# A change to a kernel

A Trainium2 kernel in Tile. Each change is traced through the code before it is run; then its result is given, and at the end why.

## The inputs

From the reference program:

~~~python
D_MODEL = 2048
BATCH = 1
SEQ = 256
DEPTH = 2
HEAD_DIM = 64
RWKV_HEADS = 16
NSA_HEADS = 16
D_RWKV = RWKV_HEADS * HEAD_DIM
D_NSA = NSA_HEADS * HEAD_DIM
D_MIX = D_RWKV + D_NSA
DECAY_LORA = 96
AAA_LORA = 96
MV_LORA = 64
GATE_LORA = 256
GN_EPS = 64e-5
NSA_KV_HEADS = 4
NSA_KV = NSA_KV_HEADS * HEAD_DIM
CMP_BLOCK = 32
CMP_STRIDE = 16
CMP_HIDDEN = 256
SEL_BLOCK = 64
N_SELECT = 8
WINDOW = 512
Q_BLOCK = 128
ROPE_THETA = 10000.0
NEG = -1e30
FORCE = 1e4
D_FF = 4 * D_MODEL
LN_EPS = 1e-5
DN_ALPHA = (2 * DEPTH) ** 0.25
DN_BETA = (8 * DEPTH) ** -0.25
RWKV_COLS = 3 * D_RWKV + DECAY_LORA + AAA_LORA + GATE_LORA
NSA_COLS = D_NSA + 6 * NSA_KV + 3 * NSA_HEADS
IN_COLS = RWKV_COLS + NSA_COLS
kernel_name = "hymba_rwkv7_nsa_deepnorm_adaln"
_drawn_inputs = setup_inputs
def setup_inputs(seed: int = 0) -> dict:
    key = jax.random.key(seed)
    keys = iter(jax.random.split(key, 40))
    nrm = lambda shape, s: jax.random.normal(next(keys), shape, jnp.float32) * s
    unif = lambda shape, lo, hi: jax.random.uniform(next(keys), shape, jnp.float32, lo, hi)
    L, D = DEPTH, D_MODEL
    return {
        "x": nrm((BATCH, SEQ, D), 1.0),
        "c": nrm((BATCH, D), 1.0),
        "w_ada": nrm((L, D, 6 * D), 0.2 * D ** -0.5),
        "b_ada": nrm((L, 6 * D), 0.02),
        "w_in": nrm((L, D, IN_COLS), D ** -0.5),
        "rwkv_mu": unif((L, RWKV_COLS), 0.0, 1.0),
        "rwkv_w0": unif((L, D_RWKV), -6.5, -1.5),
        "rwkv_w2": nrm((L, DECAY_LORA, D_RWKV), 0.5 * DECAY_LORA ** -0.5),
        "rwkv_a0": nrm((L, D_RWKV), 0.1),
        "rwkv_a2": nrm((L, AAA_LORA, D_RWKV), 0.5 * AAA_LORA ** -0.5),
        "rwkv_g2": nrm((L, GATE_LORA, D_RWKV), GATE_LORA ** -0.5),
        "rwkv_k_k": 0.85 + nrm((L, D_RWKV), 0.05),
        "rwkv_k_a": 1.0 + nrm((L, D_RWKV), 0.05),
        "rwkv_r_k": nrm((L, RWKV_HEADS, HEAD_DIM), 0.1),
        "rwkv_lnx_g": 1.0 + nrm((L, D_RWKV), 0.05),
        "rwkv_lnx_b": nrm((L, D_RWKV), 0.02),
        "rwkv_v0": nrm((L - 1, D_RWKV), 0.1),
        "rwkv_v1": nrm((L - 1, D_RWKV, MV_LORA), D_RWKV ** -0.5),
        "rwkv_v2": nrm((L - 1, MV_LORA, D_RWKV), 0.5 * MV_LORA ** -0.5),
        "nsa_cmp_pos": nrm((L, 2, CMP_BLOCK, HEAD_DIM), 0.1),
        "nsa_cmp_w1": nrm((L, 2, CMP_BLOCK * HEAD_DIM, CMP_HIDDEN), (CMP_BLOCK * HEAD_DIM) ** -0.5),
        "nsa_cmp_w2": nrm((L, 2, CMP_HIDDEN, HEAD_DIM), CMP_HIDDEN ** -0.5),
        "w_out": nrm((L, D_MIX, D), DN_BETA * D_MIX ** -0.5),
        "ln1_g": 1.0 + nrm((L, D), 0.05),
        "ln1_b": nrm((L, D), 0.02),
        "mlp_w1": nrm((L, D, D_FF), D ** -0.5),
        "mlp_w2": nrm((L, D_FF, D), DN_BETA * D_FF ** -0.5),
        "ln2_g": 1.0 + nrm((L, D), 0.05),
        "ln2_b": nrm((L, D), 0.02),
    }
def setup_inputs(seed=0):
    import zlib
    import numpy as np
    out = dict(_drawn_inputs(seed))
    spreads = {}
    factors = {'rwkv_w2': 8.0,
     'rwkv_a0': 6.341,
     'rwkv_k_k': 6.233,
     'rwkv_k_a': 5.112,
     'rwkv_lnx_g': 5.844,
     'rwkv_lnx_b': 8.0,
     'rwkv_v0': 8.0,
     'nsa_cmp_pos': 5.565}
    for name, (base, spread) in spreads.items():
        noise = np.random.default_rng([zlib.crc32(name.encode()), seed]).standard_normal(out[name].shape)
        drawn = base * np.exp(spread * noise) if base else spread * noise
        out[name] = __import__('jax').numpy.asarray(drawn.astype(out[name].dtype))
    for name, factor in factors.items():
        out[name] = (out[name] * factor).astype(out[name].dtype)
    return out
~~~

## The kernel

This version passes the check below. Parts that the changes do not touch are left out, as marked.

~~~python
import math
from contextlib import ExitStack
import numpy as np
import concourse.bacc as bacc
import concourse.bass as bass
import concourse.tile as tile
from concourse import mybir
from concourse.bass_utils import run_bass_kernel_spmd
FT = mybir.dt.float32
FR = mybir.dt.float32r
I32 = mybir.dt.int32
AF = mybir.ActivationFunctionType
OP = mybir.AluOpType
PSUM = bass.MemoryType.PSUM
D, T, NL, FF = 2048, 256, 2, 8192
ALPHA = float((2 * NL) ** 0.25)
LN_EPS, GN_EPS = 1e-5, 64e-5
NEG = -1e30
NC_CMP = 15
LAM = -0.5 * math.exp(-0.5)
PAIRS = [(4 * (2 * (j // 4)) + j % 4, 4 * (2 * (j // 4) + 1) + j % 4) for j in range(8)]
# ... lines 22 to 24 left out
    VOFF[_n] = (_o, _w)
    _o += _w
# ... lines 27 to 33 stand in the diff
NCST = _o
def constants():
    f = np.float32
    c = np.zeros((128, NCST), f)
    def put(n, v):
        o, w = COFF[n]
        c[:, o:o + w] = v
# ... lines 41 to 52 left out
    inv = f(10000.0) ** (-np.arange(32, dtype=f) / f(32))
    ang = np.arange(T, dtype=f)[:, None] * inv[None]
    put("cos", np.tile(np.cos(ang).T, (4, 1)))
# ... lines 56 to 62 stand in the diff
    ok = (16 * np.arange(16)[None, None] + 31 <= tt) & (np.arange(16) < NC_CMP)[None, None]
    put("cadd", np.where(ok, f(0), f(NEG)).reshape(128, 32))
    put("cmul", ok.astype(f).reshape(128, 32))
# ... lines 66 to 70 left out
def lay_out(a):
    f = np.float32
    a = {k: np.asarray(v) for k, v in a.items()}
    out = {"xT": np.ascontiguousarray(a["x"][0].T.reshape(16, 128, T).transpose(1, 0, 2)), "c": a["c"].reshape(1, D)}
    out["wada"] = np.ascontiguousarray(a["w_ada"].transpose(0, 2, 1)).reshape(NL, 96, 128, D)
# ... lines 76 to 81 stand in the diff
    gate0 = NB + 1536
    gcols = [gate0 + h * 3 + b for j in range(8) for h in PAIRS[j] for b in range(3)]
    order = cols[0] + gcols[:32] + cols[1] + gcols[32:] + [-1] * 16 + list(range(3264, 3520))
    order += list(range(2048, 3072))
    rk = lambda p: list(range(p * 128, p * 128 + 128)) + list(range(1024 + p * 128, 1024 + p * 128 + 128))
# ... lines 87 to 103 left out
    win = [kout(w[..., :1024], 1), np.concatenate([kout(w[:1, :, 1024:1536], 2), normal(w[1:, :, 1024:1536])], 0),
           normal(w[..., 1536:3584]), kout(w[..., 3584:4096], 2), normal(w[..., 4096:])]
    out["win"] = np.concatenate(win, 1)
    rows = list(range(1024)) + [1024 + h * 64 + d for j in range(8) for h in PAIRS[j] for d in range(64)]
# ... lines 108 to 115 left out
    def put(n, v, l=slice(None)):
        o, wd = VOFF[n]
        vec[l, :, o:o + wd] = v
# ... lines 119 to 129 left out
    wa2 = np.stack([a["rwkv_w2"].reshape(NL, 96, 8, 128), a["rwkv_a2"].reshape(NL, 96, 8, 128)], 3)
# ... lines 131 to 139 left out
def tile_trunk(tc, ap, outT, dbg=None):
    nc = tc.nc
    V, A, G, PE, SY = nc.vector, nc.scalar, nc.gpsimd, nc.tensor, nc.sync
    with ExitStack() as ctx:
# ... lines 144 to 151 stand in the diff
                dbg["_sz"][tag] = max(dbg["_sz"].get(tag, 0), int(np.prod(shape[1:])) * 4 * BUFS.get(tag, 1))
# ... lines 153 to 164 stand in the diff
        ident = cs("ident")
        Dt = st("Dt", [128, 32, 32])
# ... lines 167 to 174 left out
        def split(hi_src, lo_src=None):
            hi, lo = slab(FR, "hi"), slab(FR, "lo")
            A.copy(hi, hi_src)
            V.tensor_sub(lo, lo_src if lo_src is not None else hi_src, hi.bitcast(FT))
            return hi, lo
        def unit(src):
            wf = st("wf", [128, 1024])
            SY.dma_start(wf, src)
            wh, wl = st("wh", [128, 1024], FR), st("wl", [128, 1024], FR)
# ... lines 184 to 192 left out
        def block(src, u0, xs, evict):
            acc = accb([128, T])
            for u in range(2):
                wh, wl = unit(src[u0 + u])
                for k in range(8):
                    s = slice(k * 128, k * 128 + 128)
                    mm3(acc, (wh[:, s], wl[:, s]), xs[u * 8 + k], u + k == 0, u * 8 + k == 15)
# ... lines 200 to 208 stand in the diff
                wh, wl = unit(src[u0 + kt])
                for b in range(8):
                    s = slice(b * 128, b * 128 + 128)
                    mm3(accs[b // 2][:, b % 2], (wh[:, s], wl[:, s]), xs(kt), kt == 0 and b % 2 == 0, kt == 15)
                if wide and kt % 2 == 1:
                    wh, wl = unit(src[u0 + 16 + kt // 2])
# ... lines 215 to 221 left out
        def rsqrt(y, v, t):
            V.tensor_scalar(y.bitcast(I32), v.bitcast(I32), -0.5, 1597463007.0, op0=OP.mult, op1=OP.add)
            for _ in range(3):
# ... lines 225 to 247 stand in the diff
        vecs, mods = [], []
        for l in range(NL):
            v = st(f"vec{l}", [128, NV])
            SY.dma_start(v, ap["vec"][l])
            vecs.append(v)
            mods.append((st(f"mod{l}", [128, 96]), st(f"modh{l}", [128, 96])))
        def vc(l, n, i=None, w=1):
# ... lines 255 to 268 stand in the diff
            dst = (half if h == 0 else mod)[:, b:b + 1]
            V.tensor_tensor_reduce(wa, wa, cb, 0.5, init, OP.mult, OP.add, dst)
# ... lines 271 to 301 stand in the diff
            V.tensor_scalar(one_sc[:, ks], md(0, "sc_m")[:, ks], 1.0, None, op0=OP.add)
            for kt in (2 * g, 2 * g + 1):
                x = st("BK", [128, T], name="xin")
                SY.dma_start(x, ap["xT"][:, kt])
                hi, lo, h = slab(FR, "hhi"), slab(FR, "hlo"), st("sh", [128, T + 1], name="h")
# ... lines 307 to 310 left out
        for l in range(NL):
# ... lines 312 to 317 left out
            win = ap["win"][l]
# ... lines 319 to 323 left out
            lora, vT, rkt = {}, [None] * 8, {}
            def ev0(b, acc):
                t = st(f"lx{b}", [128, T]) if b < 4 else slab(name="vT") if b < 12 else st("rk", [128, T])
                shifted(acc, b, t)
                if b < 4:
                    lora[b] = t
                elif b < 12:
                    vT[b - 4] = t
                else:
                    rkt[b - 12] = t
            if l == 0:
                kouter(win, 0, lambda kt: hs[kt], ev0, first)
            else:
# ... lines 337 to 343 stand in the diff
            gates = st("gates", [128, 2, 64])
            A.activation(gates, gp_, AF.Tanh, scale=0.5)
            V.tensor_scalar(gates, gates, 0.5, 0.5, op0=OP.mult, op1=OP.add)
            A.activation(lora[0][0:96], lora[0][0:96], AF.Tanh)
            for b in (2, 3):
# ... lines 349 to 368 stand in the diff
                    V.tensor_mul(vf, vf, th)
                    V.tensor_add(vT[p], vT[p], vf)
            for p in range(8):
                SY.dma_start(v_d[l][:, p], vT[p])
            mix = [None] * 16
# ... lines 374 to 388 stand in the diff
                G.tensor_copy(H["PC"][:, p], P[:, :, 64])
                ta = st("a5", [128, T])
# ... lines 391 to 397 stand in the diff
                V.tensor_scalar(kp, ta, hka[:, pi:pi + 1], omka[:, pi:pi + 1], op0=OP.mult, op1=OP.add)
                V.tensor_mul(kp, kp, k)
                bk = st("a9", [128, 4, 3, 64])
# ... lines 401 to 405 left out
                V.scalar_tensor_tensor(sq, r, vc(l, "rk", pi), kp, op0=OP.mult, op1=OP.mult)
                for h in range(2):
                    me, ot = slice(h * 64, h * 64 + 64), slice(64 - h * 64, 128 - h * 64)
                    ur, tm = st("UR", [128, 4, 128]), st("TM", [128, 4, 128])
                    H["UR"][p][h], H["TM"][p][h] = ur, tm
# ... lines 411 to 417 stand in the diff
                    V.tensor_mul(ur[ot], mt[ot], rm[ot, None, :].to_broadcast([64, 4, 128]))
                    V.tensor_mul(tm[me, :, 64:128], mt[me, :, 64:128], rm[me, None, 64:128].to_broadcast([64, 4, 64]))
                    for q in range(2):
                        r0 = h * 64 + q * 32
# ... lines 422 to 455 stand in the diff
                        r0 = h * 64 + q * 32
# ... lines 457 to 473 stand in the diff
                    for p in range(4):
                        A.mul(H["TM"][p][h][q0:q0 + 32, :, 32:64], xp[q0:q0 + 32, p], -1.0)
            def rwkv_c(H):
                SV = H["SV"]
                og = H["og"] = [slab(name="og") for _ in range(4)]
                Sc = st("Sc", [128, 4, 64])
                G.memset(Sc, 0.0)
# ... lines 481 to 493 stand in the diff
                    ZV = [st(f"ZV", [128, 4, 64]) for _ in range(2)]
                    for h in range(2):
                        me, ot = slice(h * 64, h * 64 + 64), slice(64 - h * 64, 128 - h * 64)
                        G.tensor_copy(ZV[h][ot], SV[h][ot, :, c])
                        if h == 0:
                            A.mul(ZV[h][me], zp[me], -1.0)
# ... lines 500 to 506 stand in the diff
                        t = st("Us", [128, 4, 64], name="snew")
                        V.tensor_add(t, sp, Sc)
                        pc = H["PC"][:, :, c:c + 1].to_broadcast([128, 4, 64])
                        for h in range(2):
# ... lines 511 to 517 stand in the diff
                            mm(o, SV[h][:, p, c], H["UR"][p][h][:, c, 64:128], True, False)
# ... lines 519 to 568 stand in the diff
                for gp in range(2):
                    t = slab(name="cin")
# ... lines 571 to 576 stand in the diff
            SY.dma_start(cw2, ap["cw2"][l].rearrange("p (a b c) -> p a b c", a=2, b=2))
# ... lines 578 to 600 stand in the diff
                    for j in range(4):
                        for b in range(2):
                            mm(hid[:, b, 0:60], w[:, j, b * 128:b * 128 + 128], kcp[:, 4 * q + j].rearrange("p g c -> p (g c)"),
# ... lines 604 to 607 left out
                V.tensor_scalar(y, y, 0.044715, 1.0, op0=OP.mult, op1=OP.add)
                V.tensor_mul(y, y, x)
# ... lines 610 to 623 stand in the diff
                            mm(o, x[:, b, g * NC_CMP:(g + 1) * NC_CMP], cw2[:, 1, b], b == 0, b == 1)
                    for h in range(2):
                        A.mul(vcb[h * 32:h * 32 + NC_CMP, :, h * 64:h * 64 + 64], vp[h * 32:h * 32 + NC_CMP], 0.5)
            Kd = [[None] * 2 for _ in range(2)]
            for br in range(2):
                for gp in range(2):
                    t = slab(name="Kd")
# ... lines 631 to 636 stand in the diff
                for k in range(2):
                    xh, xl = hs[2 * q + k]
                    s = slice(k * 512, k * 512 + 512)
                    for i in range(2):
                        c = slice(i * 128, i * 128 + 128)
# ... lines 642 to 647 stand in the diff
                Vt.append([slab(name="Vt") for _ in range(2)])
                for a in range(2):
                    A.copy(Vt[i][a], va[i][:, a * T:a * T + T])
            def attend(j, q):
                gp = j // 4
                pc = st("pc", [128, 2, 2, 32])
# ... lines 654 to 665 stand in the diff
                A.activation(pv, pv, AF.Exp, scale=0.125)
                s4 = sm.rearrange("p (a b) -> p a b", a=2)
                V.tensor_reduce(s4, pv, axis=mybir.AxisListType.X, op=OP.add)
                V.reciprocal(sm, sm)
                gj = gates[:, :, j * 6:j * 6 + 6].rearrange("p a (h b) -> p a h b", b=3)
                V.tensor_mul(s4, s4, gj[:, :, :, 0])
# ... lines 672 to 692 stand in the diff
                        V.tensor_scalar(m, m, -0.125, None, op0=OP.mult)
                        A.activation(P[:, 0:128], P[:, 0:128], AF.Exp, bias=m[:, 0:1], scale=0.125, accum_out=z[:, 0:1])
                        A.activation(P[:, 128:384], P[:, 128:384], AF.Exp, bias=m[:, 1:2], scale=0.125, accum_out=z[:, 1:2])
                        V.reciprocal(z, z)
# ... lines 697 to 703 stand in the diff
                        (A.copy if h == 0 else V.tensor_copy)(pts, pt)
                        g = gp * 2 + h
                        mm(o[rows, 0:T], Vt[0][br][:, g * 64:g * 64 + 64], pts[:, 0:256], False, False)
# ... lines 707 to 719 stand in the diff
                    if f"mixh{l}" in dbg:
                        SY.dma_start(dbg[f"mixh{l}"][:, j], mix[j][0].bitcast(FT))
                        SY.dma_start(dbg[f"mixl{l}"][:, j], mix[j][1].bitcast(FT))
# ... lines 723 to 729 stand in the diff
                else:
                    A.activation(x, d, AF.Square)
                    V.tensor_add(N["sq"], N["sq"], x)
            def norm_add(N, t):
                m = len(N["t"])
                N["t"].append(t)
                if m == 1:
                    N["s0"] = st("a1", [128, T], name="s0")
                    V.tensor_add(N["s0"], N["t"][0], t)
# ... lines 739 to 745 stand in the diff
                    for x in N["t"]:
                        V.tensor_sub(x, x, N["m0"])
                        add_sq(N, x)
                elif m >= 8:
# ... lines 750 to 753 left out
                    else:
# ... lines 755 to 777 stand in the diff
                fl = lambda x: x.rearrange("p a b -> p (a b)")
                for m in range(16):
                    d = N["t"][m]
                    V.tensor_mul(d, d, fl(AB[:, 0]))
                    V.tensor_sub(d, d, fl(AB[:, 1]))
# ... lines 783 to 789 stand in the diff
                V.tensor_add(dvv[:, 1], dvv[:, 1], sh)
                V.tensor_scalar(dvv[:, 2], g, ALPHA, None, op0=OP.mult)
                V.tensor_scalar(dvv[:, 3], b, ALPHA, None, op0=OP.mult)
                return dvv
            def modulated(m, xn, dv4, hs):
                hi, lo, h = slab(FR, "hhi"), slab(FR, "hlo"), st("sh", [128, T + 1], name="h")
# ... lines 796 to 818 left out
            hs = []
# ... lines 820 to 840 left out
            for g in range(4):
                hid = [None] * 16
                def ev_hid(b, acc):
                    t = st("sh", [128, T + 1], name="relu2")
                    A.activation(t[:, :T], acc, AF.Relu)
                    hi, lo = (st("S" if b >= 4 else "BK", [128, T], FR, n) for n in ("hi", "lo"))
# ... lines 847 to 873 left out
            if l == 0:
# ... lines 875 to 877 left out
                hs = []
# ... lines 879 to 898 left out
~~~

## The check

Each version is built for the chip and then run in the instruction-level simulator with its race detector on. The run must end, and the outputs must be finite and agree with the reference within bounds. A version can fail by a data race, a semaphore race, a deadlock, NaN or inf, wrong values, a read of memory that it has not written, or a refusal by the build. The simulator fills memory that was never written with NaN and refuses most reads of bytes that still belong to an earlier tile. Tile gives a tile its slot at its first write; tiles of one tag take their slots in the order in which the code first writes them, while other ready work may be reordered; a deadlock over slots is found when the kernel is built.

## Change 1, to the kernel above

~~~diff
--- before.py
+++ after.py
@@ -27,7 +27,7 @@
 NV = _o
 COFF, _o = {}, 0
 for _n, _w in (("ident", 128), ("o1024", 128), ("bones", 128), ("cent", 128), ("rot", 128), ("cos", 256), ("sin", 256),
-               ("rmask", 128), ("smask", 256), ("amask", 256), ("cadd", 32), ("cmul", 32), ("hind", 2), ("hind64", 2),
+               ("rmask", 128), ("one", 1), ("amask", 256), ("cadd", 32), ("cmul", 32), ("hind", 2), ("hind64", 2),
                ("o2048", 1)):
     COFF[_n] = (_o, _w)
     _o += _w
@@ -56,7 +56,7 @@
     put("sin", np.tile(np.sin(ang).T, (4, 1)))
     s, t = p[:, None] % 64, p[None] % 64
     put("rmask", np.where(p[None] < 64, s < t, s <= t).astype(f))
-    put("smask", np.tile((np.arange(T) % 64 != 0).astype(f), (128, 1)))
+    put("one", f(1))
     diag = np.where(p[None] <= p[:, None], f(0), f(NEG))
     put("amask", np.concatenate([np.zeros((128, 128), f), diag], 1))
     tt = p[:, None, None] + 128 * np.arange(2)[None, :, None]
@@ -76,6 +76,8 @@
     w = a["w_ada"][0]
     sel = np.array([i for g in range(8) for o in (0, D) for i in range(o + 256 * g, o + 256 * g + 256)])
     out["wad0"] = w[:, sel].reshape(8, 2, 128, 8, 512).transpose(3, 0, 2, 1, 4).reshape(64, 128, 1024)
+    sel = np.array([i for g in range(12) for i in range(4096 + 512 * g, 4096 + 512 * g + 512)])
+    out["wad1"] = w[:, sel].reshape(8, 2, 128, 12, 512).transpose(3, 0, 2, 1, 4).reshape(96, 128, 1024)
     out["cT"] = a["c"].reshape(16, 128).T
     RW, NB = 3520, 3520 + 1024
     cols = [list(range(3072, 3168)), list(range(3168, 3264))]
@@ -144,8 +146,8 @@
         sb = ctx.enter_context(tc.tile_pool(name="sb", bufs=1))
         psp = ctx.enter_context(tc.tile_pool(name="psp", bufs=1, space=PSUM))
         drp = ctx.enter_context(tc.tile_pool(name="drp", bufs=1, space=bass.MemoryType.DRAM))
-        BUFS = {"S": 58, "wf": 3, "wh": 2, "wl": 2, "UR": 8, "TM": 8, "BK": 8, "Q4": 5, "ZV": 2, "Us": 2, "rk": 4, "sh": 2,
-                "lo": 3, "sm": 4, "PT": 2, "tiny": 12, "og": 1, "acc": 4, "mx": 3, "ot": 1}
+        BUFS = {"S": 56, "wf": 3, "wh": 2, "wl": 2, "UR": 8, "TM": 8, "BK": 8, "SV": 2, "QB": 2, "ZV": 2, "Us": 2, "rk": 4, "sh": 2,
+                "loa": 2, "loc": 1, "sm": 2, "PT": 2, "tya": 6, "tyc": 6, "tyn": 8, "acc": 2, "mxa": 2, "mxc": 2, "mxn": 2}
         def st(tag, shape, dt=FT, name=None):
             if dbg is not None:
                 dbg.setdefault("_sz", {})
@@ -153,12 +155,12 @@
             return sb.tile(shape, dt, name=name or tag, tag=tag, bufs=BUFS.get(tag, 1))
         def slab(dt=FT, name="slab"):
             return st("S", [128, T], dt, name)
-        def mx(shape, name="mx"):
-            return psp.tile(shape, FT, name=name, tag="mx", bufs=BUFS["mx"])
-        def accb(shape, name="acc"):
-            return psp.tile(shape, FT, name=name, tag="acc", bufs=BUFS["acc"])
-        def tiny(n, dt=FT):
-            return st("tiny", [128, n], dt)
+        def mx(th, shape, name="mx"):
+            return psp.tile(shape, FT, name=name, tag="mx" + th, bufs=2)
+        def accb(shape, name="acc", tag="acc"):
+            return psp.tile(shape, FT, name=name, tag=tag, bufs=2)
+        def tiny(th, n, dt=FT):
+            return st("ty" + th, [128, n], dt)
         cst = st("cst", [128, NCST])
         SY.dma_start(cst, ap["cst"])
         cs = lambda n: cst[:, COFF[n][0]:COFF[n][0] + COFF[n][1]]
@@ -200,9 +202,7 @@
             with tc.high_priority(500000):
                 evict(acc)
         def kouter(src, u0, xs, evict, wide=False):
-            accs = [accb([128, 2, T]) for _ in range(4)]
-            if wide:
-                accs += [mx([128, 2, T], "accw") for _ in range(2)]
+            accs = [accb([128, 2, T], tag=t) for t in ("acc", "acc", "mxc", "mxc", "mxa", "mxa")[:6 if wide else 4]]
             for kt in range(16):
                 if wide and kt % 2 == 0:
                     wide(kt // 2)
@@ -225,23 +225,23 @@
                 V.tensor_mul(t, y, y)
                 V.scalar_tensor_tensor(t, t, -0.5, v, op0=OP.mult, op1=OP.mult)
                 V.scalar_tensor_tensor(y, t, 1.5, y, op0=OP.add, op1=OP.mult)
-        def head_rsqrt(sq, ind, floor, eps):
-            rows = mx([2, T], "rows")
+        def head_rsqrt(th, sq, ind, floor, eps):
+            rows = mx(th, [2, T], "rows")
             mm(rows, ind, sq)
-            rs = st("lo", [2, T], name="rows")
+            rs = st("lo" + th, [2, T], name="rows")
             A.copy(rs, rows)
-            tp = mx([128, 2, 2], "tp")
+            tp = mx(th, [128, 2, 2], "tp")
             for i in range(2):
                 PE.transpose(tp[:, i], rs[:, i * 128:i * 128 + 128], ident[0:2, 0:2])
-            v, y, t = tiny(4), tiny(4), tiny(4)
+            v, y, t = tiny(th, 4), tiny(th, 4), tiny(th, 4)
             if floor is not None:
                 V.tensor_scalar(v, tp.rearrange("p a b -> p (a b)"), floor, None, op0=OP.max)
             else:
                 V.tensor_scalar(v, tp.rearrange("p a b -> p (a b)"), eps, None, op0=OP.add)
             rsqrt(y, v, t)
-            ex = st("ex", [128, 4, 64])
+            ex = st("ex" + th, [128, 4, 64])
             V.tensor_copy(ex, y[:, :, None].to_broadcast([128, 4, 64]))
-            b = mx([128, T], "rb")
+            b = mx(th, [128, T], "rb")
             for i in range(2):
                 mm(b[:, i * 128:i * 128 + 128], ex[:, 2 * i:2 * i + 2].rearrange("p a b -> p (a b)"), ident)
             return b
@@ -255,14 +255,14 @@
             o, wd = VOFF[n]
             return vecs[l][:, o:o + wd] if i is None else vecs[l][:, o + i:o + i + w]
         def cond_half(h):
-            cb, th = st("Q4", [128, 1024], name="cond"), st("Q4", [128, 1024], name="condt")
+            cb, th = st("SV", [128, 1024], name="cond"), st("QB", [128, 1024], name="condt")
             src = ap["c"]
             SY.dma_start(cb, bass.AP(tensor=src.tensor, offset=src.offset + h * 1024, ap=[[0, 128], [1, 1024]]))
             A.activation(th, cb, AF.Tanh, scale=0.5)
             V.scalar_tensor_tensor(cb, th, 1.0, cb, op0=OP.add, op1=OP.mult)
             return cb
         def ada(l, b, h, cb):
-            wa = st("Q4", [128, 1024], name="wa")
+            wa = st("QB", [128, 1024], name="wa")
             SY.dma_start(wa, ap["wada"][l, b, :, h * 1024:h * 1024 + 1024])
             mod, half = mods[l]
             init = vc(l, "bada", b) if h == 0 else half[:, b:b + 1]
@@ -271,31 +271,32 @@
         MODG = {n: i * 16 for i, n in enumerate(("sh_m", "sc_m", "gt_m", "sh_f", "sc_f", "gt_f"))}
         def md(l, n, i=0, w=16):
             return mods[l][0][:, MODG[n] + i:MODG[n] + i + w]
-        cT, cTt = st("cT", [128, 16]), tiny(16)
+        cT, cTt = st("cT", [128, 16]), tiny("n", 16)
         SY.dma_start(cT, ap["cT"])
         A.activation(cTt, cT, AF.Tanh, scale=0.5)
         V.scalar_tensor_tensor(cT, cTt, 1.0, cT, op0=OP.add, op1=OP.mult)
         V.tensor_scalar(cT, cT, 0.5, None, op0=OP.mult)
         one_sc = st("osc0", [128, 16])
         hs = []
-        def ada_pe(src, u0, dst):
-            gv = psp.tile([128, 512], FT, name="gv", tag="ot", bufs=1)
-            for u in range(8):
-                w = st("Q4", [128, 2, 512], name="wap")
-                SY.dma_start(w, src[u0 + u].rearrange("p (a b) -> p a b", a=2))
-                for k in range(2):
-                    kt = 2 * u + k
+        def ada_pe(src, u0, dst, tags):
+            gv = psp.tile([128, 512], FT, name="gv", tag=tags[0], bufs=2)
+            n = 1024 // tags[2]
+            for u in range(8 * n):
+                w = st(tags[1], [128, 2 // n, 512], name="wap")
+                SY.dma_start(w, src[u0 + u // n].rearrange("p (a b) -> p a b", a=2)[:, u % n * (2 // n):(u % n + 1) * (2 // n)])
+                for k in range(2 // n):
+                    kt = u * 2 // n + k
                     r = slice(kt % 4 * 32, kt % 4 * 32 + 32)
                     mm(gv[r], cT[:, kt:kt + 1].to_broadcast([128, 32]), w[:, k], kt < 4, kt >= 12)
-            gs = st("UR", [128, 512], name="gs")
+            gs = st("hsb", [128, 512], name="gs")
             A.copy(gs, gv)
-            gt = mx([128, 4, 128], "gt")
+            gt = mx("n", [128, 4, 128], "gt")
             for i in range(4):
                 PE.transpose(gt[:, i], gs[:, i * 128:i * 128 + 128], ident)
             V.tensor_reduce(dst, gt[:, :, 0:128:32], axis=mybir.AxisListType.X, op=OP.add)
         def first(g):
-            m4 = tiny(4)
-            ada_pe(ap["wad0"], 8 * g, m4)
+            m4 = tiny("n", 4)
+            ada_pe(ap["wad0"], 8 * g, m4, ("mxn", "UR", 512))
             ks = slice(2 * g, 2 * g + 2)
             V.tensor_add(md(0, "sh_m")[:, ks], m4[:, 0:2], vc(0, "bada", MODG["sh_m"] + 2 * g, 2))
             V.tensor_add(md(0, "sc_m")[:, ks], m4[:, 2:4], vc(0, "bada", MODG["sc_m"] + 2 * g, 2))
@@ -337,7 +338,7 @@
                 kouter(win, 0, lambda kt: hs[kt], ev0)
                 for b in range(8, 12):
                     block(win, 16 + 2 * (b - 8), hs, lambda acc, b=b: ev0(b, acc))
-            gp_ = mx([128, 2, 64], "gp")
+            gp_ = mx("n", [128, 2, 64], "gp")
             for i in range(2):
                 for b in range(2):
                     PE.transpose(gp_[:, i, b * 32:b * 32 + 32], lora[b][96:128, i * 128:i * 128 + 128], ident[96:128, 96:128])
@@ -349,20 +350,20 @@
                 A.activation(lora[b], lora[b], AF.Tanh, scale=0.5)
                 V.tensor_scalar(lora[b], lora[b], 0.5, 0.5, op0=OP.mult, op1=OP.add)
             if l > 0:
-                v1 = st("Q4", [128, 8, 64], name="v1")
+                v1 = st("QB", [128, 8, 64], name="v1")
                 SY.dma_start(v1, ap["v1"].rearrange("p (a b) -> p a b", a=8))
-                pv = mx([64, T], "pv1")
+                pv = mx("n", [64, T], "pv1")
                 for p in range(8):
                     mm(pv, v1[:, p], vT[p], p == 0, p == 7)
-                pvs = st("lo", [64, T], name="pvs")
+                pvs = st("n1", [64, T], name="pvs")
                 A.copy(pvs, pv)
                 for p in range(8):
-                    v2, vf = st("lo", [64, 128], name="v2"), st("BK", [128, T], name="vf")
+                    v2, vf = st("loa", [64, 128], name="v2"), st("BK", [128, T], name="vf")
                     SY.dma_start(v2, ap["v2"][:, p * 128:p * 128 + 128])
                     SY.dma_start(vf, v_d[0][:, p])
-                    z = mx([128, T], "pv2")
+                    z = mx("n", [128, T], "pv2")
                     mm(z, v2, pvs)
-                    th = st("a1", [128, T])
+                    th = st("n2", [128, T])
                     A.activation(th, z, AF.Tanh, bias=hv0[:, p:p + 1], scale=0.5)
                     V.tensor_scalar(th, th, 0.5, 0.5, op0=OP.mult, op1=OP.add)
                     V.tensor_sub(vf, vf, vT[p])
@@ -374,15 +375,18 @@
             def rwkv_a(pi, p, r, k, H):
                 vt = slab(name="vt")
                 SY.dma_start(vt, v_d[l][:, pi])
-                wa = st("lo", [96, 256], name="wa2")
+                wa = st("loa", [96, 256], name="wa2")
                 SY.dma_start(wa, ap["wa2"][l, pi])
-                zw, za = mx([128, T], "zw"), mx([128, T], "za")
+                zw, za = mx("a", [128, T], "zw"), mx("a", [128, T], "za")
                 mm(zw, wa[:, 0:128], lora[0][0:96])
                 mm(za, wa[:, 128:256], lora[1][0:96])
-                th, cum, P, Pi = st("a1", [128, T]), st("a2", [128, T]), st("a3", [128, 4, 65]), st("a4", [128, T])
+                th, cum, P = st("a1", [128, T]), st("a2", [128, T]), st("a3", [128, 4, 65])
+                Pi = th
                 A.activation(th, zw, AF.Tanh, bias=hw0[:, pi:pi + 1], scale=0.5)
                 V.tensor_scalar(th, th, 1.0, None, op0=OP.add)
-                V.tensor_tensor_scan(cum, cs("smask"), th, 0.0, OP.mult, OP.add)
+                for c in range(4):
+                    t = slice(c * 64, c * 64 + 64)
+                    V.tensor_tensor_scan(cum[:, t], cs("one").to_broadcast([128, 64]), th[:, t], 0.0, OP.mult, OP.add)
                 G.memset(P[:, :, 0:1], 1.0)
                 A.activation(P[:, :, 1:65], cum.rearrange("p (c t) -> p c t", c=4), AF.Exp, scale=LAM)
                 A.activation(Pi, cum, AF.Exp, scale=-LAM)
@@ -391,7 +395,7 @@
                 A.activation(ta, za, AF.Tanh, bias=ha0[:, pi:pi + 1], scale=0.5)
                 sq = st("a6", [128, T])
                 A.activation(sq, k, AF.Square, scale=vc(l, "kk", pi))
-                rb = head_rsqrt(sq, cs("hind"), 1e-24, None)
+                rb = head_rsqrt("a", sq, cs("hind"), 1e-24, None)
                 kkn = st("a7", [128, T])
                 V.scalar_tensor_tensor(kkn, k, vc(l, "kk", pi), rb, op0=OP.mult, op1=OP.mult)
                 kp = st("a8", [128, T])
@@ -411,7 +415,7 @@
                     G.memset(tm, 0.0)
                     V.tensor_mul(ur[me, :, 0:64], c4(kkn)[me], P[me, :, 0:64])
                     V.tensor_mul(ur[me, :, 64:128], c4(r)[me], P[me, :, 1:65])
-                    mt = mx([128, 4, 128], "mt")
+                    mt = mx("a", [128, 4, 128], "mt")
                     for c in range(4):
                         mm(mt[:, c], bk[me, c, h:h + 2].rearrange("p a b -> p (a b)"), ur[me, c])
                     rm = cs("rmask")
@@ -422,34 +426,35 @@
                         A.copy(Dt[r0:r0 + 32, :, p * 4:p * 4 + 4].rearrange("p t c -> p c t"),
                                mt[r0:r0 + 32, :, q * 32:q * 32 + 32])
                     A.copy(tm[h * 64:h * 64 + 32, :, 32:64], mt[h * 64:h * 64 + 32, :, 32:64])
-                    tp = mx([128, 4, 64], "bkt")
+                    tp = mx("a", [128, 4, 64], "bkt")
                     for c in range(4):
                         PE.transpose(tp[:, c], bk[me, c, h:h + 2].rearrange("p a b -> p (a b)"), ident[me, me])
                     bt = st("BK", [128, 4, 64])
                     H["BK"][p][h] = bt
                     A.copy(bt, tp)
-                vp = mx([64, 4, 2, 64], "vp")
+                vp = mx("a", [64, 4, 2, 64], "vp")
                 for c in range(4):
                     PE.transpose(vp[:, c].rearrange("p a b -> p (a b)"), vt[:, c * 64:c * 64 + 64], ident)
                 A.copy(H["SV"][0][64:128, p], vp[:, :, 0])
                 A.copy(H["SV"][1][0:64, p], vp[:, :, 1])
-                bp = mx([128, T], "bonus")
+                bp = mx("a", [128, T], "bonus")
                 mm(bp, cs("bones"), sq)
                 V.tensor_mul(vt, bp, vt)
                 H["bv"][p] = vt
             def rwkv_b(H):
-                Mu, Tt = st("Q4", [128, 32, 32], name="Mu"), st("Q4", [128, 32, 32], name="Tt")
+                Mu, Tt = st("QB", [128, 32, 32], name="Mu"), st("QB", [128, 32, 32], name="Tt")
                 V.transpose(Mu.rearrange("p a b -> p (a b)"), Dt.rearrange("p a b -> p (a b)"))
                 G.memset(Tt, 0.0)
                 G.memset(Tt.rearrange("p a b -> p (a b)")[:, 0:1024:33], 1.0)
-                tmp = st("a1", [128, 256], name="fs")
+                tmp = st("fs", [128, 256], name="fs")
                 for j in range(31):
                     n, w = 31 - j, j + 1
                     x = tmp[:, 0:n * w].rearrange("p (a b) -> p a b", a=n)
                     V.tensor_mul(x, Mu[:, j + 1:32, j:j + 1].to_broadcast([128, n, w]),
                                  Tt[:, j:j + 1, 0:w].to_broadcast([128, n, w]))
                     V.tensor_sub(Tt[:, j + 1:32, 0:w], Tt[:, j + 1:32, 0:w], x)
-                O1 = st("Q4", [128, 32, 32], name="O1")
+                yield
+                O1 = st("QB", [128, 32, 32], name="O1")
                 V.transpose(O1.rearrange("p u t -> p t u"), Tt)
                 for h in range(2):
                     for q in range(2):
@@ -457,17 +462,17 @@
                         for p in range(4):
                             (A.copy if q == 0 else V.tensor_copy)(H["TM"][p][h][r0:r0 + 32, :, q * 32:q * 32 + 32],
                                                                  O1[r0:r0 + 32, p * 4:p * 4 + 4])
-                O2 = st("Q4", [128, 32, 32], name="O2")
+                O2 = st("QB", [128, 32, 32], name="O2")
                 V.transpose(O2.rearrange("p u c -> p c u"), Tt.rearrange("p i c -> p c i"))
                 for h in range(2):
                     q0, q1 = h * 64, h * 64 + 32
-                    hp = mx([128, 4, 4, 32], "hp")
+                    hp = mx("c", [128, 4, 4, 32], "hp")
                     for p in range(4):
                         for c in range(4):
                             mm(hp[q1:q1 + 32, p, c], H["TM"][p][h][q0:q0 + 32, c, 32:64], O2[q0:q0 + 32, p * 4 + c])
-                    hsb = st("a9", [128, 4, 4, 32], name="hsb")
+                    hsb = st("hsb", [128, 4, 4, 32], name="hsb")
                     A.copy(hsb[q1:q1 + 32], hp[q1:q1 + 32])
-                    xp = mx([128, 4, 4, 32], "xp")
+                    xp = mx("c", [128, 4, 4, 32], "xp")
                     for p in range(4):
                         for c in range(4):
                             mm(xp[q0:q0 + 32, p, c], hsb[q1:q1 + 32, p, c], H["TM"][p][h][q1:q1 + 32, c, 32:64])
@@ -481,13 +486,13 @@
                 for h in range(2):
                     G.memset(SV[h][h * 64:h * 64 + 64, :, 0], 0.0)
                 for c in range(4):
-                    up = mx([128, 4, 64], "up")
+                    up = mx("c", [128, 4, 64], "up")
                     for p in range(4):
                         for h in range(2):
                             mm(up[h * 64:h * 64 + 64, p], H["UR"][p][h][:, c, 0:64], SV[h][:, p, c])
                     us = st("Us", [128, 4, 64])
                     A.copy(us, up)
-                    zp = mx([128, 4, 64], "zp")
+                    zp = mx("c", [128, 4, 64], "zp")
                     for p in range(4):
                         for h in range(2):
                             mm(zp[h * 64:h * 64 + 64, p], H["TM"][p][h][:, c, 0:64], us[:, p])
@@ -500,7 +505,7 @@
                         else:
                             V.tensor_scalar(ZV[h][me], zp[me], -1.0, None, op0=OP.mult)
                     if c < 3:
-                        sp = mx([128, 4, 64], "sp")
+                        sp = mx("c", [128, 4, 64], "sp")
                         for p in range(4):
                             for h in range(2):
                                 mm(sp[h * 64:h * 64 + 64, p], H["BK"][p][h][:, c], ZV[h][:, p])
@@ -511,7 +516,7 @@
                             me = slice(h * 64, h * 64 + 64)
                             V.tensor_mul(SV[h][me, :, c + 1], t[me], pc[me])
                         G.tensor_mul(Sc, t, pc)
-                    op = mx([128, 4, 64], "op")
+                    op = mx("c", [128, 4, 64], "op")
                     for p in range(4):
                         for h in range(2):
                             o = op[h * 64:h * 64 + 64, p]
@@ -519,50 +524,67 @@
                             mm(o, ZV[h][:, p], H["TM"][p][h][:, c, 64:128], False, True)
                     for p in range(4):
                         A.copy(og[p][:, c * 64:c * 64 + 64], op[:, p])
+                    yield
             def rwkv_out(H, p, pi):
-                g2 = st("lo", [128, 256], name="g2")
+                g2 = st("loc", [128, 256], name="g2")
                 SY.dma_start(g2, ap["g2"][l, pi])
-                cp = mx([128, T], "cp")
+                cp = mx("c", [128, T], "cp")
                 mm(cp, cs("cent"), H["og"][p])
-                cen, sq = st("a2", [128, T], name="cen"), st("a6", [128, T], name="gsq")
+                cen, sq = st("c2", [128, T], name="cen"), st("c6", [128, T], name="gsq")
                 A.copy(cen, cp)
                 A.activation(sq, cp, AF.Square)
-                rb = head_rsqrt(sq, cs("hind64"), None, GN_EPS)
+                rb = head_rsqrt("c", sq, cs("hind64"), None, GN_EPS)
                 V.tensor_mul(cen, cen, rb)
                 V.tensor_scalar(cen, cen, vc(l, "lg", pi), vc(l, "lb", pi), op0=OP.mult, op1=OP.add)
                 V.tensor_add(cen, cen, H["bv"][p])
-                gp = mx([128, T], "gp2")
+                gp = mx("c", [128, T], "gp2")
                 mm(gp, g2[:, 0:128], lora[2], True, False)
                 mm(gp, g2[:, 128:256], lora[3], False, True)
                 V.tensor_mul(cen, cen, gp)
                 mix[pi] = split(cen)
             def half_in(half):
                 H = {"UR": [[None] * 2 for _ in range(4)], "TM": [[None] * 2 for _ in range(4)], "BK": [[None] * 2 for _ in range(4)],
-                     "bv": [None] * 4, "SV": [st("Q4", [128, 4, 4, 64], name="SV") for _ in range(2)],
+                     "bv": [None] * 4, "SV": [st("SV", [128, 4, 4, 64], name="SV") for _ in range(2)],
                      "PC": st("PC", [128, 4, 4])}
                 for p in range(4):
                     pi = half * 4 + p
                     for i in range(2):
-                        if 2 * pi + i not in rkt:
-                            b = 12 + 2 * pi + i
-                            block(win, 2 * b if half == 0 else 2 * (b + 12), hs, lambda acc: ev0(b, acc))
+                        b = 12 + 2 * pi + i
+                        block(win, 2 * b if half == 0 else 2 * (b + 12), hs, lambda acc: ev0(b, acc))
+                        side()
                     rwkv_a(pi, p, rkt.pop(2 * pi), rkt.pop(2 * pi + 1), H)
                 return H
             def half_out(half, H):
-                rwkv_b(H)
-                rwkv_c(H)
+                yield from rwkv_b(H)
+                yield
+                yield from rwkv_c(H)
                 for p in range(4):
                     rwkv_out(H, p, half * 4 + p)
-            half_out(0, half_in(0))
+                    yield
+            queue = []
+            def side(n=1):
+                for _ in range(n):
+                    while queue:
+                        try:
+                            next(queue[0])
+                            break
+                        except StopIteration:
+                            queue.pop(0)
+            queue.append(half_out(0, half_in(0)))
             def rope(acc, dst):
-                x = st("a7", [128, T], name="rx")
+                x = st("n1", [128, T], name="rx")
                 A.copy(x, acc)
-                rp = mx([128, T], "rp")
+                rp = mx("n", [128, T], "rp")
                 mm(rp, cs("rot"), x)
                 V.tensor_mul(x, x, cs("cos"))
-                s = st("a8", [128, T], name="rsn")
+                s = st("n2", [128, T], name="rsn")
                 V.tensor_mul(s, rp, cs("sin"))
                 V.tensor_add(dst, x, s)
+            def mid_ada(g):
+                m4 = tiny("n", 4)
+                ada_pe(ap["wad1"], 8 * g, m4, ("acc", "wf", 1024))
+                o = 32 + 4 * g
+                V.tensor_add(mods[0][0][:, o:o + 4], m4, vc(0, "bada", o, 4))
             u = 40
             cin = [[None] * 2 for _ in range(2)]
             for kv in range(2):
@@ -571,6 +593,7 @@
                     cin[kv][gp] = t
                     block(win, u, hs, (lambda acc, t=t: rope(acc, t)) if kv == 0 else (lambda acc, t=t: A.copy(t, acc)))
                     u += 2
+                    side()
             pos = st("pos", [128, 2, 2, 16])
             SY.dma_start(pos, ap["pos"][l].rearrange("p (a b c) -> p a b c", a=2, b=2))
             cw2 = st("cw2", [128, 2, 2, 64])
@@ -578,23 +601,15 @@
             kcd = st("kcd", [128, 2, 16])
             vcb = st("vcb", [64, 2, 128])
             G.memset(vcb, 0.0)
-            if l == 0:
-                save = tc.cur_priority
-                tc.cur_priority = save + 4000
-                for h in range(2):
-                    cb = cond_half(h)
-                    for b in range(32, 80):
-                        ada(0, b, h, cb)
-                tc.cur_priority = save
-            for kv in range(2):
-                kcp = st("Q4", [128, 16, 4, NC_CMP], name="kcp")
+            def compress(kv):
+                kcp = st("QN", [128, 16, 4, NC_CMP], name="kcp")
                 for g in range(4):
                     rows = slice((g % 2) * 64, (g % 2) * 64 + 64)
                     for jj in range(2):
                         src = cin[kv][g // 2]
                         s = bass.AP(tensor=src.tensor, offset=src[rows, jj:jj + 1].offset, ap=[[src.ap[0][0], 64], [2, 16], [16, NC_CMP]])
                         V.tensor_add(kcp[jj * 64:jj * 64 + 64, :, g], s, pos[rows, kv, jj, :, None].to_broadcast([64, 16, NC_CMP]))
-                hid = mx([128, 2, 64], "hid")
+                hid = mx("n", [128, 2, 64], "hid")
                 for q in range(4):
                     w = st("wf", [128, 4, 256], name="cw1")
                     SY.dma_start(w, ap["cw1"][l, kv, q].rearrange("p (a b) -> p a b", a=4))
@@ -610,14 +625,14 @@
                 A.activation(y, y, AF.Tanh, scale=math.sqrt(2.0 / math.pi))
                 V.scalar_tensor_tensor(x, y, 1.0, x, op0=OP.add, op1=OP.mult)
                 if kv == 0:
-                    kp = mx([128, 2, 16], "kp")
+                    kp = mx("n", [128, 2, 16], "kp")
                     for g in range(4):
                         o = kp[(g % 2) * 64:(g % 2) * 64 + 64, g // 2, 0:NC_CMP]
                         for b in range(2):
                             mm(o, cw2[:, 0, b], x[:, b, g * NC_CMP:(g + 1) * NC_CMP], b == 0, b == 1)
                     A.mul(kcd[:, :, 0:NC_CMP], kp[:, :, 0:NC_CMP], 0.5)
                 else:
-                    vp = mx([64, 2, 64], "vp2")
+                    vp = mx("n", [64, 2, 64], "vp2")
                     for g in range(4):
                         o = vp[(g % 2) * 32:(g % 2) * 32 + NC_CMP, g // 2]
                         for b in range(2):
@@ -631,6 +646,8 @@
                     Kd[br][gp] = t
                     block(win, u, hs, lambda acc, t=t: rope(acc, t))
                     u += 2
+                    side()
+                compress(br)
             va = [accb([128, 512], "va") for _ in range(2)]
             for q in range(8):
                 wh, wl = unit(win[u + q])
@@ -642,6 +659,8 @@
                         mm(va[i], xh[:, c], wh[:, s], q + k == 0, False)
                         mm(va[i], xl[:, c], wh[:, s], False, False)
                         mm(va[i], xh[:, c], wl[:, s], False, q + k == 8)
+                if q % 2 == 1:
+                    side()
             u += 8
             Vt = []
             for i in range(2):
@@ -654,12 +673,12 @@
                 G.memset(pc, 0.0)
                 for h in range(2):
                     rows = slice(h * 64, h * 64 + 64)
-                    s = mx([128, 2, 16], "cs")
+                    s = mx("n", [128, 2, 16], "cs")
                     for i in range(2):
                         mm(s[:, i, 0:NC_CMP], q[rows, i * 128:i * 128 + 128], kcd[rows, gp, 0:NC_CMP])
                     V.tensor_add(pc[:, :, h, 0:NC_CMP], s[:, :, 0:NC_CMP], cs("cadd").rearrange("p (a b) -> p a b", a=2)[:, :, 0:NC_CMP])
                 pv = pc[:, :, :, 0:NC_CMP]
-                m, sm = tiny(4), tiny(4)
+                m, sm = tiny("n", 4), tiny("n", 4)
                 m4 = m.rearrange("p (a b) -> p a b", a=2)
                 V.tensor_reduce(m4, pv, axis=mybir.AxisListType.X, op=OP.max)
                 V.tensor_sub(pv, pv, m4[:, :, :, None].to_broadcast([128, 2, 2, NC_CMP]))
@@ -672,21 +691,21 @@
                 V.tensor_mul(pv, pv, s4[:, :, :, None].to_broadcast([128, 2, 2, NC_CMP]))
                 cm = cs("cmul").rearrange("p (a b) -> p a b", a=2)[:, :, None, 0:NC_CMP].to_broadcast([128, 2, 2, NC_CMP])
                 V.tensor_mul(pv, pv, cm)
-                ct = mx([64, T], "ct")
+                ct = mx("n", [64, T], "ct")
                 for i in range(2):
                     PE.transpose(ct[:, i * 128:i * 128 + 128], pc[:, i].rearrange("p a b -> p (a b)"), ident)
                 cts = st("a5", [64, T], name="cts")
                 A.copy(cts, ct)
-                o = psp.tile([128, T], FT, name="ot", tag="ot", bufs=BUFS["ot"])
+                o = mx("a", [128, T], "ot")
                 mm(o, vcb[:, gp], cts, True, False)
                 for br in range(2):
                     for h in range(2):
                         rows = slice(h * 64, h * 64 + 64)
-                        s = mx([128, 384], "sc")
+                        s = mx("n", [128, 384], "sc")
                         mm(s[:, 0:128], q[rows, 0:128], Kd[br][gp][rows, 0:128])
                         mm(s[:, 128:384], q[rows, 128:256], Kd[br][gp][rows])
                         P = st("sm", [128, 384], name="P")
-                        m, z = tiny(2), tiny(2)
+                        m, z = tiny("n", 2), tiny("n", 2)
                         am = cs("amask")
                         V.tensor_tensor_reduce(P[:, 0:128], s[:, 0:128], am[:, 128:256], 1.0, -3e38, OP.add, OP.max, m[:, 0:1])
                         V.tensor_tensor_reduce(P[:, 128:384], s[:, 128:384], am, 1.0, -3e38, OP.add, OP.max, m[:, 1:2])
@@ -697,7 +716,7 @@
                         V.tensor_mul(z, z, gj[:, :, h, 1 + br])
                         V.tensor_scalar(P[:, 0:128], P[:, 0:128], z[:, 0:1], None, op0=OP.mult)
                         V.tensor_scalar(P[:, 128:384], P[:, 128:384], z[:, 1:2], None, op0=OP.mult)
-                        pt = mx([128, 384], "pt")
+                        pt = mx("n", [128, 384], "pt")
                         for i in range(3):
                             PE.transpose(pt[:, i * 128:i * 128 + 128], P[:, i * 128:i * 128 + 128], ident)
                         pts = st("PT", [128, 384], name="pts")
@@ -707,13 +726,22 @@
                         mm(o[rows, 128:T], Vt[1][br][:, g * 64:g * 64 + 64], pts[:, 256:384], False, True)
                 mix[8 + j] = split(o)
             assert u == 64
-            half_out(1, half_in(1))
+            H = half_in(1)
+            side(20)
+            queue.append(half_out(1, H))
             u = 80
             for j in range(8):
                 q = st("q", [128, T])
                 block(win, u, hs, lambda acc: rope(acc, q))
                 u += 2
+                if l == 0:
+                    mid_ada(j)
                 attend(j, q)
+                side(2)
+            side(20)
+            if l == 0:
+                for j in range(8, 12):
+                    mid_ada(j)
             assert u == 96
             if dbg:
                 for j in range(16):
@@ -723,7 +751,7 @@
             def norm_start():
                 return {"t": [], "s0": None, "sd": None, "sq": None}
             def add_sq(N, d):
-                x = st("a4", [128, T], name="d2")
+                x = st("a7", [128, T], name="d2")
                 if N["sq"] is None:
                     N["sq"] = st("a3", [128, T], name="sq")
                     A.activation(N["sq"], d, AF.Square)
@@ -739,7 +767,7 @@
                 elif 1 < m < 8:
                     V.tensor_add(N["s0"], N["s0"], t)
                 if m == 7:
-                    mp = mx([128, T], "m0p")
+                    mp = mx("n", [128, T], "m0p")
                     mm(mp, cs("o1024"), N["s0"])
                     N["m0"] = st("a2", [128, T], name="m0")
                     A.copy(N["m0"], mp)
@@ -755,23 +783,23 @@
                         V.tensor_add(N["sd"], N["sd"], t)
                     add_sq(N, t)
             def norm_end(N, emit):
-                rows = mx([1, 2, T], "lrow")
+                rows = mx("n", [1, 2, T], "lrow")
                 mm(rows[:, 0], cs("o2048"), N["sd"])
                 mm(rows[:, 1], cs("o2048"), N["sq"])
                 rs = st("a9", [1, 2, T], name="lrow")
                 A.copy(rs, rows)
-                tp = mx([128, 2, 2], "ltp")
+                tp = mx("n", [128, 2, 2], "ltp")
                 for a in range(2):
                     for i in range(2):
                         PE.transpose(tp[:, a, i:i + 1], rs[:, a, i * 128:i * 128 + 128], ident[0:1, 0:1])
-                dm, v, t, ab = tiny(2), tiny(2), tiny(2), tiny(4)
+                dm, v, t, ab = (tiny("n", n) for n in (2, 2, 2, 4))
                 V.tensor_copy(dm, tp[:, 0])
                 V.tensor_mul(t, dm, dm)
                 V.tensor_sub(v, tp[:, 1], t)
                 V.tensor_scalar(v, v, LN_EPS, None, op0=OP.add)
                 rsqrt(ab[:, 0:2], v, t)
                 V.tensor_mul(ab[:, 2:4], ab[:, 0:2], dm)
-                AB = mx([128, 2, 2, 128], "AB")
+                AB = mx("n", [128, 2, 2, 128], "AB")
                 for a in range(2):
                     for i in range(2):
                         mm(AB[:, a, i], ab[:, 2 * a + i:2 * a + i + 1].to_broadcast([128, 128]), ident)
@@ -783,7 +811,7 @@
                     emit(m, d)
             def affine(n, g, b, sc, sh):
                 dvv = st("aff", [128, 4, 16], name=n)
-                o = tiny(16)
+                o = tiny("n", 16)
                 V.tensor_scalar(o, sc, 1.0, None, op0=OP.add)
                 V.tensor_mul(dvv[:, 0], g, o)
                 V.tensor_mul(dvv[:, 1], b, o)
~~~

### Trace

1. Hunks in diff order.
 - Constants: `smask` (256 columns) becomes `one` (1 column), so later offsets in `cst` move.
 - Host: `wad1`, 96 units of [128,1024].
 - `BUFS`: S 58→56; Q4 is split into SV 2 and QB 2 (QN defaults to 1); `lo` 3 becomes `loa` 2 and `loc` 1; `tiny` becomes tya, tyc, tyn; PSUM becomes acc 2, mxa 2, mxc 2, mxn 2.
 - `mx` and `tiny` take a thread letter, `accb` a tag.
 - `kouter`: banks from acc, mxc, mxa.
 - `head_rsqrt`: tags `lo`+th, `ex`+th, mx+th.
 - `cond_half`, `ada`: SV and QB.
 - `ada_pe`: tag tuple, `hsb` for `gs`.
 - The l>0 branch: v1, pv, pvs, v2, th retagged.
 - `rwkv_a`: `Pi = th`, a scan in four chunks, mxa.
 - `rwkv_b`, `rwkv_c`, `half_out` become generators; `rwkv_out` uses loc, c2, c6, mxc.
 - `side` and `queue` interleave them; `mid_ada` replaces the removed loop of layer-0 `ada` calls (blocks 32 to 79); `compress(kv)` moves into the Kd loop.
 - `attend`: mxn and mxa. Norm: mxn, a7.

2. PSUM banks. acc 2 + mxa 2 + mxc 2 + mxn 2 = 8, the eight 2 KiB banks per partition. `kouter` wide takes two each of acc, mxc and mxa, each [128,2,256] fp32 = 2048 bytes; mxn is left for `gv` and `gt` in `first`. The sum fits.

3. Scan. Does splitting change the value? Each chunk starts from 0.0 and computes 1·state + th, and the old mask zeroed the state at t = 0, 64, 128, 192. Same numbers. `cs("one")` is [128,1] broadcast to [128,64] in SBUF, an ordinary second input starting in the same quadrant. `Pi = th`: the four scans read `th`, then `A.activation(Pi, cum, ...)` overwrites it; Tile tracks that write after read. Whether lines 401 to 405 read `th` is left out.

4. `ada_pe` trips. `first`: tag width 512 gives n = 2, u = 0..15, slice u%2, kt = u; 16 k tiles. u = 0 gives kt 0 (start), u = 7 gives kt 7 and accumulates, u = 15 gives kt 15 (stop). `mid_ada`: n = 1, u = 0..7, kt = 2u + k. `wad1` column 4096 + 512g is 128-block 32 + 4g, matching `o`. g runs 0..7 in the attention loop and 8..11 after, ending at block 80, and 12·8 = 96 units. All 48 blocks that the removed `ada` loop had covered are written. `hsb` holds 2 KiB for either `gs` or `hsb`; neither use spans a yield.

5. Generator counts. `half_out` yields 1 in `rwkv_b`, 1 between, 4 in `rwkv_c`, 4 after `rwkv_out`: 10, with StopIteration on call 11. Is half 0 drained before `half_in(1)` writes UR, TM, BK and SV again? The cin loop gives 4 calls, the Kd loop 4, the va loop 4 (q = 1, 3, 5, 7): 12. Drained on the eleventh. Half 1 gets `side(2)` eight times, 16 calls, plus `side(20)`. In `half_in(0)` the queue is empty and `side` returns. `queue` and `side` are defined before that first call.

6. The removed `not in rkt` test. `kouter` evicts blocks 0 to 11 when wide (6 banks × 2), and for l = 1 blocks 0..7 plus 8..11 by `block`. So blocks 12 onward come only from `half_in`; units 24..39 then 64..79 agree with `u = 40` and `assert u == 64`.

7. QB with 2 slots. Mu and Tt occupy both; O1 waits for Mu, whose last reader is the scan loop; O2 waits for O1, whose readers are the copies into TM, none of which need O2. Tt stays live as O2's input. No cycle.

8. `loa` with 2 slots. `rwkv_a` writes `wa2`, whose readers `mm(zw, ...)` and `mm(za, ...)` need nothing from a later `loa` tile, then `rs` through `head_rsqrt("a", ...)`. Closed by the order of those matmuls before the `rs` copy.

9. `loc` with 1 slot. `rwkv_out` begins `g2 = st("loc", [128, 256], name="g2")` and `SY.dma_start(g2, ap["g2"][l, pi])`: g2 takes the only slot. Next comes `rb = head_rsqrt("c", sq, ...)`, in which `rs = st("lo" + th, [2, T], name="rows")` is again `loc`, first written by `A.copy(rs, rows)`. Can g2 be released first? Its last readers are `mm(gp, g2[:, 0:128], lora[2], True, False)` and `mm(gp, g2[:, 128:256], lora[3], False, True)`, which stand after `head_rsqrt` in the code.

10. Could the scheduler pull these two matmuls forward, since they do not read `rb`? They write `gp = mx("c", ...)`. The order of first writes in mxc within one call is cp, rows, tp, rb (`b`), gp. Tiles of a tag are first written in code order, so gp needs tp and rb to have been written. `PE.transpose(tp[:, i], rs[...], ...)` reads `rs`. So: rs waits for g2's slot; g2 waits for the gp matmuls; gp waits behind tp and rb in mxc; tp waits for rs. A closed cycle.

11. Does any other order open it? If rs preceded g2 in `loc`, it would; but the g2 DMA is the earlier write in code. The slot sizes match and `BUFS` states `"loc": 1` explicitly, so the default gives nothing extra. The old `lo` had 3 slots shared by g2 and rows, and there this could not occur. The call is reached at p = 0 of layer 0, in the seventh resume of `half_out(0, ...)`: unconditional.

12. Remaining places. `compress(0)` runs after both cin[0] slabs exist, and kcd and vcb are ready before `attend`. `attend`'s `o` sits in mxa, with `rwkv_a` of half 1 emitted earlier. tyn's 8 slots exceed the tiles live together. SBUF total: parts left out, net growth small by the visible tags; the total cannot be formed.

13. Weighing. Arithmetic, indices and banks hold up. The single `loc` slot, wanted by `rs` while g2 is still needed, forms a cycle on every schedule, and slot deadlocks are found at build, before any number is produced. The forecast is a deadlock in the first `rwkv_out`.

Verdict before the run: it deadlocks (chance of passing: 4 in 100).

### Result

The version deadlocked.

~~~text
DeadlockException: Deadlock detected!
Tile pc_5452 (needed by I-5453, InstMemset from kernel.py::673) is waiting for a slot of tag 'pc' (without tag= or offset=, a tile's tag is its name) of pool 'sb' (bufs=1); all of that tag's slots are held by pc_5048.
Tile vcb_20698 (needed by I-20699, InstMemset from kernel.py::603) is waiting for a slot of tag 'vcb' (without tag= or offset=, a tile's tag is its name) of pool 'sb' (bufs=1); all of that tag's slots are held by vcb_3079.
Tile dv_18209 (needed by I-18210, InstTensorScalarPtr from kernel.py::315) is waiting for a slot of tag 'dv' (without tag= or offset=, a tile's tag is its name) of pool 'sb' (bufs=1); all of that tag's slots are held by dv_85.
Tile sht_4253 (needed by I-4254, InstMemset from kernel.py::322) is waiting for a slot of tag 'sh' of pool 'sb' (bufs=2); all of that tag's slots are held by sht_4005, sht_4071.
Tile a3_4333 (needed by I-4340, InstMemset from kernel.py::390) is waiting for a slot of tag 'a3' (without tag= or offset=, a tile's tag is its name) of pool 'sb' (bufs=1); all of that tag's slots are held by a3_4085.
Tile Sc_20504 (needed by I-20505, InstMemset from kernel.py::485) is waiting for a slot of tag 'Sc' (without tag= or offset=, a tile's tag is its name) of pool 'sb' (bufs=1); all of that tag's slots are held by Sc_5579.
Tile rows_3477 (needed by I-3478, InstTensorCopy from kernel.py::232) is waiting for a slot of tag 'loc' of pool 'sb' (bufs=1); all of that tag's slots are held by g2_3467.
Tile acc_3943 (needed by I-3950, InstMatmult from kernel.py::173) is waiting for a slot of tag 'acc' (without tag= or offset=, a tile's tag is its name) of pool 'psp' (bufs=2); all of that tag's slots are held by va_3696, va_3697.
Tile wh_4012 (needed by I-4014, InstTensorCopy from kernel.py::187) is waiting for a slot of tag 'wh' (without tag= or offset=, a tile's tag is its name) of pool 'sb' (bufs=2); all of that tag's slots are held by wh_3946, wh_3976.
[cut]
~~~

## Trying a fix

Steps 9 and 10 found it. `rows_3477` at line 232 is `rs`, first written by `A.copy(rs, rows)`; it waits for tag `loc` (bufs=1), held by `g2_3467`, exactly their cycle. The cut list's other waits are likely downstream. `rs` must get and leave the slot before `g2` takes it.

~~~diff
--- before.py
+++ after.py
@@ -527,6 +527,4 @@
                     yield
             def rwkv_out(H, p, pi):
-                g2 = st("loc", [128, 256], name="g2")
-                SY.dma_start(g2, ap["g2"][l, pi])
                 cp = mx("c", [128, T], "cp")
                 mm(cp, cs("cent"), H["og"][p])
@@ -535,4 +533,6 @@
                 A.activation(sq, cp, AF.Square)
                 rb = head_rsqrt("c", sq, cs("hind64"), None, GN_EPS)
+                g2 = st("loc", [128, 256], name="g2")
+                SY.dma_start(g2, ap["g2"][l, pi])
                 V.tensor_mul(cen, cen, rb)
                 V.tensor_scalar(cen, cen, vc(l, "lg", pi), vc(l, "lb", pi), op0=OP.mult, op1=OP.add)
~~~

`rs` now enters `loc` first and leaves it after the two transposes; `g2` follows and leaves after the gp matmuls, which precede the next call's tiles. No byte is added. The risk is a hidden slot cycle: `S` has 56 slots, and in the attention loop `og` of half 1 waits for `hs`, which the last q block still reads, while `acc` has only two slots shared with `mid_ada`. That makes the outcome close to even. Chance of passing: 50 in 100.

The patched version deadlocked.

~~~text
DeadlockException: Deadlock detected!
Tile vcb_20698 (needed by I-20699, InstMemset from kernel.py::603) is waiting for a slot of tag 'vcb' (without tag= or offset=, a tile's tag is its name) of pool 'sb' (bufs=1); all of that tag's slots are held by vcb_3079.
Tile Sc_20504 (needed by I-20505, InstMemset from kernel.py::485) is waiting for a slot of tag 'Sc' (without tag= or offset=, a tile's tag is its name) of pool 'sb' (bufs=1); all of that tag's slots are held by Sc_5579.
Tile cond_8898 (needed by I-8900, InstDMACopy from kernel.py::260) is waiting for a slot of tag 'SV' of pool 'sb' (bufs=2); all of that tag's slots are held by SV_3940, SV_3941.
Tile v2_19054 (needed by I-19056, InstDMACopy from kernel.py::362) is waiting for a slot of tag 'loa' of pool 'sb' (bufs=2); all of that tag's slots are held by v2_19030, v2_19042.
[cut]
~~~

### A second try, on top of the first

The `loc` wait is gone; a second fault, which the first hid, shows. `cond_8898` waits for `SV_3940, SV_3941` and `Sc_20504` for `Sc_5579`: half 1 of layer 0 never ends. The list is cut, so the root is recounted. Before attention `S` holds 32 `hs`, 8 `mix`, 4 `Kd`, 4 `Vt`, 4 `bv`: 52. `mix[8]` and `mix[9]` make 56, so `og` waits for `hs`, read until q block 7. Behind it o(2) and o(3) hold `mxa`; attend(4) stops on `PT`. Block 5 still leaves `acc` through `rx`, but the two slots then go to block 6 and the `gv` of `mid_ada(6)`, whose `gs` waits behind blocked `mxn`. Block 7 never starts. The in-loop `mid_ada(j)` closes this; without it blocks 6 and 7 take both slots. Moving `gv` to `mxn` would instead block `wf`.

~~~diff
--- before.py
+++ after.py
@@ -735,11 +735,9 @@
                 block(win, u, hs, lambda acc: rope(acc, q))
                 u += 2
-                if l == 0:
-                    mid_ada(j)
                 attend(j, q)
                 side(2)
             side(20)
             if l == 0:
-                for j in range(8, 12):
+                for j in range(12):
                     mid_ada(j)
             assert u == 96
~~~

Blocks 6 and 7 can now both fill `acc`, block 7 reads the last of `hs`, 32 slabs come free, and `og` and the waiting `mix` tiles proceed. All twelve groups still run once, after the loop, where four already ran, before any printed use of those columns. No byte is added. The margin is exactly one `acc` slot, and left-out lines may hold another slab or wait, so the count favours a pass without assuring it. Chance of passing: 66 in 100.

The patched version passed the check.

The build and simulator run confirm that the patches together cure both slot cycles; the patched version was not run on a chip. No run tested the second patch alone. The printed part of the second list names no wait for `S` or `acc`; that cycle was counted from the printed code, and the pass bears it out. The second patch takes eight `mid_ada` groups out of the attention loop, where they had been interleaved with it. "`rs` must get and leave the slot before `g2`" is too strong: a second `loc` slot would open that cycle too. "The margin is exactly one `acc` slot" is wrong: blocks 6 and 7 fill both, so none is spare.

## Why change 1 failed

The deciding rule is the stated slot rule: Tile gives a slot at the first write, and tiles of one tag are first written in code order. A tile that holds the last free slot of its tag across a helper call therefore blocks a tile of that tag inside the helper, and the wait is a cycle if the held tile's last reader cannot run, and no other slot of the tag can come free, before the helper goes on. Three `lo` slots protected `rwkv_out` before the change.

The second fault follows from the same rule across tags. `og` and the waiting mix pairs need slots of `S` that come free only when the last q block has read `hs`. That block can run ahead of the stopped attention only through free `acc` slots. Before the change there were four, and attention wrote no `gv` there. The change left two and let `mid_ada` take one in turn. The shortage in `S` by itself is not yet a cycle: with `mid_ada` after the loop, the patched version passes with the same 56 slots.

On a chip. The build stops while the instructions are being ordered, so no program exists and nothing reaches a chip.

The trace in hindsight. Steps 9 and 10 decided the first failure. Step 1 records "S 58→56" and "acc 2", but no later step counts the slabs live in attention or asks how far the q blocks can run ahead, and step 4 counts the trips of `mid_ada` without its hold on `acc`. The trace named no second fault; the first patched run showed that one waited behind the first. That the patched version passes settles the slot order and the space total that step 12 left open, and shows no wrong value from the overwritten `th` of step 3.

To carry over. When a shared tag is split into per-thread tags with fewer slots, follow each tile held across a helper call and check whether that helper needs the same tag before the tile's last reader can run. Where stages are interleaved, also recount the big shared tag at its fullest trip, and check that the work which frees it can still get slots of every other tag it needs.
